# A change to a kernel

A Trainium2 kernel in Tile. Each change is traced through the code before it is run; then its result is given, and at the end why.

## The inputs

From the reference program:

~~~python
D_MODEL = 2048
BATCH = 1
SEQ = 256
DEPTH = 1
MIX_WIDTH = D_MODEL
DIFF_WIDTH = MIX_WIDTH // 2
MLA_WIDTH = MIX_WIDTH - DIFF_WIDTH
DIFF_HEAD_DIM = 64
DIFF_V_DIM = 2 * DIFF_HEAD_DIM
DIFF_HEADS = DIFF_WIDTH // DIFF_V_DIM
DIFF_ROT_DIM = DIFF_HEAD_DIM // 4
ROPE_THETA = 500000.0
LAMBDA_INIT_STD = 0.1
MLA_V_DIM = 128
MLA_HEADS = MLA_WIDTH // MLA_V_DIM
MLA_NOPE_DIM = 128
MLA_ROPE_DIM = 64
MLA_ROPE_THETA = 10000.0
Q_LORA_RANK = D_MODEL // 4
KV_LORA_RANK = D_MODEL // 8
D_FF = 4 * D_MODEL
Q_BLOCK = 128
NORM_EPS = 1e-6
N_MOD = 6
DIFF_Q_COLS = DIFF_HEADS * 2 * DIFF_HEAD_DIM
DIFF_K_COLS = DIFF_HEADS * 2 * DIFF_HEAD_DIM
DIFF_V_COLS = DIFF_HEADS * DIFF_V_DIM
IN_COLS = DIFF_Q_COLS + DIFF_K_COLS + DIFF_V_COLS + Q_LORA_RANK + KV_LORA_RANK + MLA_ROPE_DIM
FOX_HEADS = 8
FOX_HEAD_DIM = 128
FOX_WIDTH = FOX_HEADS * FOX_HEAD_DIM
NSA_HEADS = 8
NSA_KV_GROUPS = 2
NSA_HPG = NSA_HEADS // NSA_KV_GROUPS
NSA_QK_DIM = 192
NSA_V_DIM = 128
CMP_BLOCK = 32
def setup_inputs(seed=0):
    out = dict(first_inputs(seed))
    for name, value in second_inputs(seed + 1).items():
        if name != "x":
            out[name + "_2"] = value
    return out
def setup_inputs(seed=0):
    import zlib
    import numpy as np
    out = dict(_drawn_inputs(seed))
    spreads = {}
    factors = {'g_norm_mix': 8.0,
     'lambda_q1': 200.0,
     'lambda_k1': 64.0,
     'lambda_q2': 8.0,
     'lambda_k2': 8.0,
     'g_diff_sub': 6.597,
     'g_q_a': 8.0,
     'g_kv_a': 8.0,
     'g_norm_ffn': 3.283,
     'norm_attn_2': 5.527,
     'fox_f_bias_2': 64.0,
     'fox_q_gain_2': 8.0,
     'fox_k_gain_2': 8.0,
     'nsa_q_gain_2': 8.0,
     'nsa_kc_gain_2': 8.0,
     'nsa_ks_gain_2': 8.0,
     'nsa_kw_gain_2': 8.0,
     'cmp_pe_k_2': 8.0,
     'cmp_pe_v_2': 42.794,
     'norm_ffn_2': 4.033}
    for name, (base, spread) in spreads.items():
        noise = np.random.default_rng([zlib.crc32(name.encode()), seed]).standard_normal(out[name].shape)
        drawn = base * np.exp(spread * noise) if base else spread * noise
        out[name] = __import__('jax').numpy.asarray(drawn.astype(out[name].dtype))
    for name, factor in factors.items():
        out[name] = (out[name] * factor).astype(out[name].dtype)
    return out
~~~

## The kernel

This version passes the check below. Parts that the changes do not touch are left out, as marked.

~~~python
from contextlib import ExitStack
import numpy as np
import concourse.bass as bass
import concourse.tile as tile
from concourse import mybir
from concourse._compat import with_exitstack
F32 = mybir.dt.float32
F32R = mybir.dt.float32r
BF16 = mybir.dt.bfloat16
I32 = mybir.dt.int32
AF = mybir.ActivationFunctionType
OP = mybir.AluOpType
AX = mybir.AxisListType
P = 128
T = 256
D = 2048
EPS = 1e-6
BIG = 1e30
RAW_BUFS = 6
SPLIT_BUFS = 4
MORE_RAW = 2
def insert(ap, pos, step, n):
    a = [list(d) for d in ap.ap]
    a.insert(pos, [step, n])
    return bass.AP(tensor=ap.tensor, offset=ap.offset, ap=a)
class HL:
    def __init__(self, hi, lo):
        self.hi, self.lo = hi, lo
    def __getitem__(self, idx):
        return HL(self.hi[idx], self.lo[idx])
class Kernel:
    def __init__(self, ctx, tc, a, out, offs):
        self.tc, self.nc, self.a, self.out, self.offs = tc, tc.nc, a, out, offs
        self.ctx = ctx
        pool = lambda name, bufs, **k: ctx.enter_context(tc.tile_pool(name=name, bufs=bufs, **k))
# ... lines 36 to 41 left out
        gap.tile([P, 88], F32, name="gap")
# ... lines 43 to 52 left out
    def acc(self):
        return self.ps_acc.tile([P, 512], F32, tag="acc", name="acc")
    def trp(self):
        return self.ps_tr.tile([P, 512], F32, tag="tr", name="tr")
    def att(self):
        return self.ps_at.tile([P, 512], F32, tag="at", name="at")
    def tiny(self, tag, n, dt=F32, bufs=None):
        return self.sm.tile([P, n], dt, tag=tag, name=tag, bufs=bufs)
    def s(self, name, lo=0, hi=None, rows=P):
        o, n = self.offs[name]
        return self.small[0:rows, o + lo:o + (n if hi is None else hi)]
    def rsqrt(self, ms, n, tag, pool=False):
        v = self.nc.vector
        e = self.nc.gpsimd if pool else v
        ti = self.tiny("rs_i", n, I32)
        v.tensor_scalar(ti, ms.bitcast(I32), 1, None, op0=OP.logical_shift_right)
        y = self.tiny(tag, n)
        v.tensor_scalar(y.bitcast(I32), ti, -1.0, 1597463007.0, op0=OP.mult, op1=OP.add)
        h = self.tiny("rs_h", n)
        v.tensor_scalar(h, ms, -0.5, None, op0=OP.mult)
        t = self.tiny("rs_t", n)
        cols = [slice(i, i + 1) for i in range(n)]
        for _ in range(3):
            if n <= 2:
                for c in cols:
                    e.tensor_scalar(t[:, c], y[:, c], y[:, c], h[:, c], op0=OP.mult, op1=OP.mult)
                for c in cols:
                    e.tensor_scalar(y[:, c], t[:, c], 1.5, y[:, c], op0=OP.add, op1=OP.mult)
            else:
                e.tensor_mul(t, y, y)
                e.tensor_mul(t, t, h)
                if pool:
                    e.tensor_scalar(t, t, 1.5, None, op0=OP.add)
                    e.tensor_mul(y, y, t)
                else:
                    v.scalar_tensor_tensor(y, t, 1.5, y, op0=OP.add, op1=OP.mult)
        return y
    def mean_rsqrt(self, ss, n, count, tag, pool=False):
        ms = self.tiny("ms", n)
        self.nc.vector.tensor_scalar(ms, ss, 1.0 / count, EPS, op0=OP.mult, op1=OP.add)
        return self.rsqrt(ms, n, tag, pool)
    def split(self, dst, src, scale=None):
        if scale is None:
            self.nc.scalar.activation(dst.hi, src, AF.Copy)
            self.nc.vector.tensor_sub(dst.lo, src, dst.hi.bitcast(F32))
        else:
            self.nc.scalar.activation(dst.hi, src, AF.Copy, scale=scale)
            self.nc.vector.scalar_tensor_tensor(dst.lo, src, scale, dst.hi.bitcast(F32),
                                                op0=OP.mult, op1=OP.subtract)
    def hl_tile(self, pool, shape, tag, bufs=None):
        hi = pool.tile(shape, F32R, tag=tag + "h", name=tag + "h", bufs=bufs)
        lo = pool.tile(shape, F32R, tag=tag + "l", name=tag + "l", bufs=bufs)
        return HL(hi, lo)
    def mm3(self, out, x, w, start, stop):
        mm = self.nc.tensor.matmul
        mm(out, lhsT=x.hi, rhs=w.hi, start=start, stop=False)
        mm(out, lhsT=x.hi, rhs=w.lo, start=False, stop=False)
        mm(out, lhsT=x.lo, rhs=w.hi, start=False, stop=stop)
    def T(self, out, in_):
        n = in_.shape[0]
        self.nc.tensor.transpose(out, in_, self.ident[0:n, 0:n])
    def start_stream(self, plan):
        self.plan = plan
        self.dma_ptr = 0
        self.split_ptr = 0
        self.use_ptr = 0
        self.raw = {}
        self.ready = {}
        self.load()
    def load(self):
        while self.dma_ptr < len(self.plan):
            pool = next((p for p in self.raw_pools if self.raw_free[p]), None)
            if pool is None:
                return
            self.raw_free[pool] -= 1
            e = self.plan[self.dma_ptr]
            t = pool.tile([P, 1024], F32, tag="raw", name="raw")
            n = e["nk"] * e["w"]
            self.nc.sync.dma_start(t[:, :n], e["ap"])
            self.raw[self.dma_ptr] = (t, pool)
            self.dma_ptr += 1
    def split_next(self):
        e = self.plan[self.split_ptr]
        nk, n = e["nk"], e["nk"] * e["w"]
        raw, pool = self.raw.pop(self.split_ptr)
        src = raw[:, :n]
        if e["kind"] != "w":
            self.ada_part(e, src)
        else:
            hi = self.whl.tile([P, 1024], F32R, tag="wh", name="wh")
            lo = self.whl.tile([P, 1024], F32R, tag="wl", name="wl")
# ... lines 144 to 149 left out
    def run_ada(self, q):
        while ("shift_m", q) not in self.done or ("scale_m", q) not in self.done:
            self.split_next()
    def split_ahead(self):
        while len(self.ready) < self.ahead and self.split_ptr < len(self.plan):
            self.split_next()
    def get(self):
        self.split_ahead()
        while self.plan[self.use_ptr]["kind"] != "w":
            self.use_ptr += 1
        self.use_ptr += 1
        return self.ready.pop(self.use_ptr - 1)
    def ada_part(self, e, src):
        v = self.nc.vector
        sec, k = e["sec"], e["k"]
        if e["kind"] == "ada_pe":
# ... lines 166 to 171 left out
            if k == 7:
                row = self.junkp.tile([P, 512], F32, tag="junk", name="row")[0:1]
# ... lines 174 to 182 left out
        junk = self.adap.tile([P, 1024], BF16, tag="ajunk", name="ajunk", bufs=1)
# ... lines 184 to 197 left out
    def row_of(self, sec, pool):
        g = pool.tile([P, D], F32, name=sec)
        self.rows(self.mod[sec], g)
        return g
    def rows(self, cols, g, js=range(4)):
        for j in js:
            ps = self.trp()
            for i in range(4):
                kt = j * 4 + i
                self.nc.tensor.matmul(ps[:, i * P:(i + 1) * P],
                                      lhsT=cols[:, kt:kt + 1].to_broadcast([P, P]), rhs=self.ident,
                                      start=True, stop=True)
            self.nc.scalar.activation(g[:, j * 512:(j + 1) * 512], ps, AF.Copy)
    def add(self, gen, delay=1):
        f = [self.now + delay, gen]
        self.fillers.append(f)
        return f
    def advance(self, f):
        try:
            f[0] = self.now + (next(f[1]) or 2)
        except StopIteration:
            self.fillers.remove(f)
    def tick(self):
        self.now += 1
        self.step()
    def step(self):
        n = 0
        for f in list(self.fillers):
            if n == self.budget:
                break
            if f[0] <= self.now and f in self.fillers:
                n += 1
                self.advance(f)
        return n
    def ensure(self, *keys):
        for k in keys:
            start = self.now
            while k not in self.done:
                assert self.fillers and self.now < start + 1000, k
                if not self.step():
                    self.now += 1
    def drain(self):
        while self.fillers:
            if not self.step():
                self.now += 1
    def wait_for(self, *keys):
        while any(k not in self.done for k in keys):
            yield 1
    def linear(self, groups, w, evac, acc=None, first=True, last=True, needs={}):
        acc = acc or [self.acc(), self.acc()]
        n = len(groups)
        for g, xs in enumerate(groups):
            if g in needs:
                self.ensure(needs[g])
            W = self.get()
            for tt in range(2):
                for kk, x in enumerate(xs):
                    self.mm3(acc[tt][:, :w], x[:, tt * P:(tt + 1) * P], W[:, kk, :],
                             start=first and g == 0 and kk == 0,
                             stop=last and g == n - 1 and kk == len(xs) - 1)
                if last and g == n - 1 and evac:
                    evac(acc[tt][:, :w], tt)
            self.tick()
        return acc
    def halves_of(self, X, kts):
        kts = list(kts)
        return [[X[:, kts[i]], X[:, kts[i + 1]]] for i in range(0, len(kts), 2)]
    def setup(self):
# ... lines 266 to 268 left out
        self.small = self.const.tile([P, n], F32, name="small")
        nc.scalar.dma_start(self.small, a["smalls"])
        self.load_x()
        pos_i = self.const.tile([P, 2], I32, name="pos_i")
        nc.scalar.dma_start(pos_i, a["pos"])
        self.ident = self.const.tile([P, P], F32, name="ident")
        self.ones = self.const.tile([P, P], F32, name="ones")
# ... lines 276 to 278 left out
        self.mod = {k: self.const.tile([P, 16], F32, name=k)
                    for k in ("shift_m", "scale_m", "gate_m", "shift_f", "scale_f", "gate_f")}
        c = self.s("c")
        self.silu_row = self.adap.tile([P, D], F32, name="silu_row", bufs=1)
        self.silu_c = self.const.tile([P, 16], F32, name="silu_c")
# ... lines 284 to 286 left out
    def load_x(self):
        self.x = self.xp.tile([P, 2, D], F32, tag="x", name="x")
        for tt in range(2):
            self.nc.scalar.dma_start(self.x[:, tt], self.a["x"][0, tt * P:(tt + 1) * P, :])
    def rope_tables(self, pool):
# ... lines 292 to 297 left out
        ang = pool.tile([P, 2, n], F32, name="ang")
        for tt in range(2):
            v.tensor_scalar(ang[:, tt], inv, posf[:, tt:tt + 1], None, op0=OP.mult)
        k = pool.tile([P, 2, n], F32, name="angk")
        M = 12582912.0
# ... lines 303 to 311 left out
        sn = pool.tile([P, 2, n], F32, name="sn")
# ... lines 313 to 316 left out
        cs = pool.tile([P, 2, n], F32, name="cs")
        nc.scalar.activation(cs, k, AF.Sin)
        self.cos_m = self.const.tile([P, 2, 64], F32, name="cos_m")
        self.sin_m = self.const.tile([P, 2, 64], F32, name="sin_m")
        self.cos_d = self.const.tile([P, 2, 16], F32, name="cos_d")
        self.sin_d = self.const.tile([P, 2, 16], F32, name="sin_d")
# ... lines 323 to 327 left out
    def rope(self, x, cos, sin, slots, tmp):
        v = self.nc.vector
        n = cos.shape[1]
        h = n // 2
        cb = cos[:, None, :].to_broadcast([P, slots, n])
        t1, t2 = tmp[:, 0], tmp[:, 1]
        v.tensor_mul(t1, x, cb)
        v.tensor_mul(t2[:, :, 0:h], x[:, :, h:n], sin[:, None, 0:h].to_broadcast([P, slots, h]))
        v.tensor_mul(t2[:, :, h:n], x[:, :, 0:h], sin[:, None, h:n].to_broadcast([P, slots, h]))
        v.tensor_add(x, t1, t2)
    def sumsq_chunk(self, src, ss):
        junk = self.junkp.tile([P, 512], F32, tag="junk", name="junk")
        self.nc.scalar.activation(junk[:, :src.shape[1]], src, AF.Square, accum_out=ss)
    def x_hat(self, kg, r, xh):
        for tt in range(2):
            self.nc.vector.tensor_scalar(xh[:, tt], self.x[:, tt, kg * 512:(kg + 1) * 512], r[:, tt:tt + 1], None,
                                         op0=OP.mult)
    def x_hat_T(self, b, xh):
        ps = self.trp()
        for i in range(2):
            for tt in range(2):
                self.T(ps[:, i * T + tt * P:i * T + (tt + 1) * P], xh[:, tt, (b * 2 + i) * P:(b * 2 + i + 1) * P])
        return ps.rearrange("p (i t) -> p i t", i=2)
    def modulate(self, A, kt, n, src, which, h):
        for i in range(n):
            k = kt + i
            self.nc.vector.tensor_scalar(h[:, i], src[:, i], self.mod["scale_" + which][:, k:k + 1],
                                         self.mod["shift_" + which][:, k:k + 1], op0=OP.mult, op1=OP.add)
        self.split(A[:, kt:kt + n], h)
    def new_A(self):
        return self.hl_tile(self.ap_, [P, 16, T], "A")
    def lam(self):
# ... lines 360 to 368 left out
        self.neglam = self.const.tile([P, 1], F32, name="neglam")
        nc.vector.tensor_sub(self.neglam, e[:, 1:2], e[:, 0:1])
        nc.vector.tensor_scalar(self.neglam, self.neglam, -0.2, None, op0=OP.add)
        self.g08 = self.const.tile([P, 1], F32, name="g08")
        nc.vector.tensor_scalar(self.g08, self.s("g_diff_sub"), 1.0 - 0.2, None, op0=OP.mult)
    def block1_attention_proj(self):
        nc, v = self.nc, self.nc.vector
        es = ExitStack()
        keep = es.enter_context(self.tc.tile_pool(name="mla", bufs=1))
        qn = keep.tile([P, 8, T], F32, name="qn")
        kn = keep.tile([P, 8, T], F32, name="kn")
        vm = keep.tile([P, 2, 1024], F32, name="vm")
        qr = keep.tile([P, 4, T], F32, name="qr")
        kr = keep.tile([P, 2, T], F32, name="kr")
        v.memset(kr, 0.0)
        pj0 = keep.tile([P, 2, 384], F32, name="pj0")
        pj1 = keep.tile([P, 2, 384], F32, name="pj1")
        sc = -float(192.0 ** -0.5)
        with ExitStack() as e2:
            tp = e2.enter_context(self.tc.tile_pool(name="lat", bufs=1))
            self.junkp = tp
            lat = {}
            def ql_():
                if "ql" not in lat:
                    lat["ql"] = tp.tile([P, 2, 512], F32, tag="ql", name="ql")
                return lat["ql"]
            kv = tp.tile([P, 2, 384], F32, name="kv")
# ... lines 396 to 399 left out
            def ev_q(acc, tt):
                nc.scalar.activation(ql_()[:, tt], acc, AF.Copy)
                self.sumsq_chunk(acc, ssq[:, tt:tt + 1])
# ... lines 403 to 419 left out
            def ev_kv(acc, tt):
                nc.scalar.activation(kv[:, tt, 0:320], acc, AF.Copy)
                self.sumsq_chunk(acc[:, 0:256], ssk[:, tt:tt + 1])
            def ckv_gen():
                yield
                r = self.mean_rsqrt(ssk, 2, 256, "r_k")
                tmp = tp.tile([P, 2, 1, 64], F32, name="kr_tmp")
# ... lines 427 to 443 left out
            def ev_d(acc, tt):
                nc.scalar.activation(pj0[:, tt], acc, AF.Copy)
# ... lines 446 to 458 left out
            A = self.new_A()
            jobs = [([self.acc(), self.acc()], 512, ev_q, cq_gen), ([self.acc(), self.acc()], 320, ev_kv, ckv_gen),
                    ([self.att(), self.att()], 384, ev_d, None)]
            def next_x(q):
                xh = tp.tile([P, 2, 512], F32, tag="ql", name="xh")
                hh = tp.tile([P, 4, T], F32, tag="rtmp", name="hh")
                self.x_hat(q, r, xh)
                for b in range(2):
                    nc.scalar.activation(hh[:, 2 * b:2 * b + 2], self.x_hat_T(b, xh), AF.Copy)
                return hh
# ... lines 469 to 483 left out
            def ev_d1(acc, tt):
                nc.scalar.activation(pj1[:, tt], acc, AF.Copy)
# ... lines 486 to 499 left out
            qrt = tp.tile([P, 2, 512], F32, tag="ql", name="qrt")
            rtmp = tp.tile([P, 2, 8, 64], F32, tag="rtmp", name="rtmp")
            def ev_qr(acc, tt):
                nc.scalar.activation(qrt[:, tt], acc, AF.Copy)
                self.rope(qrt[:, tt].rearrange("p (h d) -> p h d", h=8), self.cos_m[:, tt], self.sin_m[:, tt],
                          8, rtmp)
            self.linear(self.halves_of(cq, range(4)), 512, ev_qr)
            def qr_gen():
                yield
                for b in range(2):
                    ps = self.trp()
                    for i in range(2):
                        for tt in range(2):
                            self.T(ps[:, i * T + tt * P:i * T + (tt + 1) * P],
                                   qrt[:, tt, (b * 2 + i) * P:(b * 2 + i + 1) * P])
                    nc.scalar.activation(qr[:, b * 2:b * 2 + 2], ps.rearrange("p (i t) -> p i t", i=2),
                                         AF.Copy, scale=sc)
                self.done.add("qr")
# ... lines 518 to 539 left out
    def p_transpose_evac(self, blocks, dst, n):
        ps = self.trp()
        rows = blocks[0][1].shape[1]
        for o, b in blocks:
            self.T(ps[0:rows, o:o + b.shape[0]], b)
        self.nc.scalar.activation(dst, ps[0:rows, 0:n], AF.Copy)
    def mla_head(self, h, t, O, wp):
# ... lines 547 to 551 left out
        for tt in range(2):
# ... lines 553 to 555 left out
        E = wp.tile([P, 512], F32, tag="E", name="E", bufs=4)
# ... lines 557 to 559 left out
        for tt in range(2):
# ... lines 561 to 566 left out
        for tt in range(2):
# ... lines 568 to 570 left out
        PT = wp.tile([P, 512], F32, tag="PT", name="PT", bufs=3)
# ... lines 572 to 580 left out
    def diff_head(self, h, pj, O, wp, kab):
        nc, v = self.nc, self.nc.vector
        mm = nc.tensor.matmul
        tmp = wp.tile([P, 2, 4, 16], F32, tag="rt", name="rt", bufs=2)
        for tt in range(2):
# ... lines 586 to 592 left out
        qT = wp.tile([P, T], F32, tag="qT", name="qT", bufs=2)
# ... lines 594 to 600 left out
        for tt in range(2):
            ps = self.att()
            mm(ps, lhsT=qT[:, tt * P:(tt + 1) * P], rhs=kab.rearrange("p c t -> p (c t)"), start=True, stop=True)
            v.tensor_reduce(nm[:, 2 * tt:2 * tt + 2], ps.rearrange("p (t k) -> p t k", t=2), axis=AX.X, op=OP.min)
            pss.append(ps)
        for tt in range(2):
            E = wp.tile([P, 2, T], F32, tag="E", name="E", bufs=4)
# ... lines 608 to 612 left out
        a = wp.tile([P, 2, T], F32, tag="E", name="a", bufs=4)
        r1 = self.tiny("r1", 4)
        w = self.tiny("wl", 2)
        for tt in range(2):
            v.reciprocal(r1[:, 2 * tt:2 * tt + 2], s[:, 2 * tt:2 * tt + 2])
            v.scalar_tensor_tensor(w[:, tt:tt + 1], s[:, 2 * tt:2 * tt + 1], self.neglam, r1[:, 2 * tt + 1:2 * tt + 2],
                                   op0=OP.mult, op1=OP.mult)
            v.scalar_tensor_tensor(a[:, tt], Es[tt][:, 1], w[:, tt:tt + 1], Es[tt][:, 0], op0=OP.mult, op1=OP.add)
        yield 3
        PT = wp.tile([P, 512], F32, tag="PT", name="PT", bufs=3)
# ... lines 623 to 625 left out
        po = self.att()
        ss = self.tiny("ssd", 2)
        for tt in range(2):
            o = po[:, tt * P:(tt + 1) * P]
# ... lines 630 to 632 left out
        on = wp.tile([P, 2, P], F32, tag="on", name="on", bufs=2)
        for tt in range(2):
            nc.scalar.activation(on[:, tt], po[:, tt * P:(tt + 1) * P], AF.Copy, scale=r1[:, 2 * tt:2 * tt + 1])
        for tt in range(2):
            junk = wp.tile([P, P], F32, tag="jk", name="jk", bufs=1)
            nc.scalar.activation(junk, on[:, tt], AF.Square, accum_out=ss[:, tt:tt + 1])
        r = self.mean_rsqrt(ss, 2, 128, "r_d", True)
        yield 3
        for tt in range(2):
            nc.scalar.activation(on[:, tt], on[:, tt], AF.Copy, scale=r[:, tt:tt + 1])
        yield 1
        ps = self.trp()
        for tt in range(2):
# ... lines 646 to 648 left out
    def block1(self):
        nc, v = self.nc, self.nc.vector
        es, mla, A, pj01 = self.block1_attention_proj()
        O = self.xp.tile([P, 16, T], F32, tag="x", name="O")
        wp = es.enter_context(self.tc.tile_pool(name="wp1", bufs=1))
        kabs = []
        for i in range(2):
            k = wp.tile([P, 2, T], F32, name=f"kab{i}")
# ... lines 657 to 659 left out
        pjs = list(pj01) + [wp.tile([P, 2, 384], F32, name=f"pj{i}") for i in (2, 3)]
# ... lines 661 to 668 left out
            def ev(acc, tt):
                nc.scalar.activation(pj[:, tt], acc, AF.Copy)
            self.linear(allk, 384, ev)
            self.add(self.diff_head(h, pj, O, wp, kabs[h % 2]))
        OT = self.new_A()
# ... lines 674 to 679 left out
        gm = wp.tile([P, D], F32, name="gm")
        def gm_gen():
            for j in range(4):
                self.rows(self.mod["gate_m"], gm, [j])
                self.done.add(("gm", j))
                yield 1
        self.add(gm_gen())
        ss = self.tiny("ss8", 8, bufs=2)
        order = [list(range(8, 12)), list(range(12, 16)), list(range(0, 4)), list(range(4, 8))]
        pre = self.halves_of(OT, order[0] + order[1] + order[2])
        post = self.halves_of(OT, order[3])
        def ev(j):
            def f(acc, tt):
                tmp = wp.tile([P, 512], F32, tag="E", name="gtmp", bufs=4)
                c = slice(j * 512, (j + 1) * 512)
                v.tensor_mul(tmp, acc, gm[:, c])
                v.tensor_add(self.x[:, tt, c], self.x[:, tt, c], tmp)
                self.sumsq_chunk(self.x[:, tt, c], ss[:, tt * 4 + j:tt * 4 + j + 1])
            return f
# ... lines 699 to 708 left out
        s2 = self.tiny("ssx", 2)
# ... lines 710 to 713 left out
    def ffn1(self, r):
        nc, v = self.nc, self.nc.vector
        es = ExitStack()
        fp = es.enter_context(self.tc.tile_pool(name="ffn1", bufs=1))
        self.junkp = fp
        A = self.new_A()
        def prep():
            xhs = [fp.tile([P, 2, 512], F32, tag="m", name="xh", bufs=2) for kg in range(2)]
            self.x_hat(0, r, xhs[0])
            for kg in range(4):
                while ("scale_f", kg) not in self.done or ("shift_f", kg) not in self.done:
                    yield 1
                for b in range(2):
                    hh = fp.tile([P, 2, T], F32, tag="rl", name="hh", bufs=2)
                    ps = self.x_hat_T(b, xhs[kg])
                    if b == 0 and kg < 3:
                        if kg > 0:
                            xhs.append(fp.tile([P, 2, 512], F32, tag="m", name="xh", bufs=2))
# ... lines 732 to 738 left out
        f = fp.tile([P, 2, D], F32, name="f")
        def new_mid(c):
            mids[c] = self.hl_tile(fp, [P, 4, T], "mid", bufs=4)
        def ev1(c, m):
            def ev(acc, tt):
                if tt == 0:
                    m.append(fp.tile([P, 2, 512], F32, tag="m", name="m", bufs=2))
                    new_mid(c)
                rl = fp.tile([P, 512], F32, tag="rl", name="rl", bufs=2)
                nc.scalar.activation(rl, acc, AF.Relu)
                v.scalar_tensor_tensor(m[0][:, tt], acc, 0.0, rl, op0=OP.max, op1=OP.mult)
            return ev
        def ff1(c):
            m = []
            self.linear(allk, 512, ev1(c, m))
            self.add(self.mid_gen(m[0], mids[c], ("mid", c)))
        def ff1_start():
            accs = [[self.acc(), self.acc()], [self.acc(), self.acc()], [self.att(), self.att()]]
            for q in range(4):
                for c in range(3):
                    m = []
                    needs = {g: ("h2", min(2 * q + g + 2, 7)) for g in range(2)} if c == 0 else {}
                    if q == 3 and c == 2:
                        self.ensure(("mid", 0))
                    self.linear(allk[2 * q:2 * q + 2], 512, ev1(c, m), acc=accs[c], first=q == 0, last=q == 3, needs=needs)
                    if q == 3:
                        self.add(self.mid_gen(m[0], mids[c], ("mid", c)))
        last = {}
        ss = self.tiny("ssl", 16, bufs=1)
        gf = fp.tile([P, D], F32, name="gfin")
        def ff2(b):
# ... lines 770 to 776 left out
            for j in range(4):
                c = slice(j * 512, (j + 1) * 512)
                def ev(acc, tt):
                    if b == 0:
                        v.tensor_copy(f[:, tt, c], acc)
                        return
                    if b < 7:
                        v.tensor_add(f[:, tt, c], acc, f[:, tt, c])
                        acc = f[:, tt, c]
                    if b >= 6:
                        v.tensor_mul(f[:, tt, c], acc, last["gate"][:, c])
                    if b == 6:
                        v.tensor_add(self.x[:, tt, c], f[:, tt, c], self.x[:, tt, c])
                    if b == 7:
                        v.tensor_add(f[:, tt, c], f[:, tt, c], self.x[:, tt, c])
                        v.tensor_mul(self.x[:, tt, c], f[:, tt, c], gf[:, c])
                        self.sumsq_chunk(f[:, tt, c], ss[:, tt * 4 + j:tt * 4 + j + 1])
                        self.sumsq_chunk(self.x[:, tt, c], ss[:, 8 + tt * 4 + j:8 + tt * 4 + j + 1])
                self.linear(groups, 512, ev, needs={2: ("mid", 2 * b + 1)})
                if b == 7:
# ... lines 797 to 806 left out
        self.r1 = self.const.tile([P, 2], F32, name="r1x")
        self.r12 = self.const.tile([P, 2], F32, name="r12")
        self.add(self.r12_gen(ss), 2)
        self.ensure(*[("z", j) for j in range(3)])
        es.close()
        return last["A"]
    def r12_gen(self, ss):
        v, e = self.nc.vector, self.nc.gpsimd
        s4 = self.tiny("s4", 4)
        v.tensor_reduce(s4, ss.rearrange("p (t j) -> p t j", t=4), axis=AX.X, op=OP.add)
        r1 = self.mean_rsqrt(s4[:, 0:2], 2, D, "r_1", True)
        ms = self.tiny("ms", 2)
        e.tensor_mul(ms, r1, r1)
        e.tensor_mul(ms, ms, s4[:, 2:4])
        e.tensor_copy(self.r1, r1)
        yield 2
        r2 = self.mean_rsqrt(ms, 2, D, "r_2", True)
        e.tensor_mul(self.r12, self.r1, r2)
        self.done.add("r12")
    def mid_gen(self, m, mid, key):
        yield
        for b in range(2):
            ps = self.trp()
            for i in range(2):
                for tt in range(2):
                    self.T(ps[:, i * T + tt * P:i * T + (tt + 1) * P], m[:, tt, (b * 2 + i) * P:(b * 2 + i + 1) * P])
            self.split(mid[:, b * 2:b * 2 + 2], ps.rearrange("p (i t) -> p i t", i=2))
        self.done.add(key)
    def xT_gen(self, A, j, gain, key):
        yield 2
        for b in range(2):
            ps = self.trp()
            for i in range(2):
                kt = j * 4 + b * 2 + i
                for tt in range(2):
                    self.T(ps[:, i * T + tt * P:i * T + (tt + 1) * P], self.x[:, tt, kt * P:(kt + 1) * P])
            for i in range(2):
                kt = j * 4 + b * 2 + i
                self.split(A[:, kt], ps[:, i * T:(i + 1) * T], self.s(gain, kt, kt + 1))
        self.done.add(key)
    def attn_consts(self, pool):
        nc = self.nc
        g, v = nc.gpsimd, nc.vector
        self.triu = pool.tile([P, T], F32, name="triu")
        g.memset(self.triu, 1.0)
        g.affine_select(out=self.triu, in_=self.triu, pattern=[[1, T]], compare_op=OP.is_ge,
                        fill=0.0, base=0, channel_multiplier=-1)
        self.maskn = pool.tile([P, T], F32, name="maskn")
# ... lines 855 to 857 left out
        self.distm = pool.tile([P, T], F32, name="distm")
        g.iota(self.distm, pattern=[[-1, T]], base=P, channel_multiplier=1, allow_small_or_imprecise_dtypes=True)
        g.affine_select(out=self.distm, in_=self.distm, pattern=[[-1, T]], compare_op=OP.is_ge,
                        fill=BIG, base=P, channel_multiplier=1)
        self.distc = pool.tile([P, 2, 15], F32, name="distc")
        g.iota(self.distc, pattern=[[P, 2], [-16, 15]], base=-31, channel_multiplier=1,
               allow_small_or_imprecise_dtypes=True)
        g.affine_select(out=self.distc, in_=self.distc, pattern=[[P, 2], [-16, 15]], compare_op=OP.is_ge,
                        fill=BIG, base=-31, channel_multiplier=1)
    def rms_heads(self, pj, n, heads, key, width):
        v = self.nc.vector
        ss = self.tiny("ssh", 2 * n)
        for tt in range(2):
            for i in range(n):
                junk = self.junkp.tile([P, 192], F32, tag="jk2", name="jk2", bufs=2)
                x = pj[:, tt, i * width:(i + 1) * width]
                v.scalar_tensor_tensor(junk[:, :width], x, 1.0, x, op0=OP.mult, op1=OP.mult,
                                       accum_out=ss[:, tt * n + i:tt * n + i + 1])
        r = self.mean_rsqrt(ss, 2 * n, width, "r_h")
        for tt in range(2):
            for i in range(n):
# ... lines 879 to 895 left out
    def flat_gen(self, src, F, nt, kind, key):
        nc, v = self.nc, self.nc.vector
        yield
        ps = self.trp()
        for g in range(2):
            for tt in range(2):
                self.T(ps[:, g * T + tt * P:g * T + (tt + 1) * P], src[:, tt, g * P:(g + 1) * P])
        pieces = [(ps, 0)]
        if kind == "k":
            ps2 = self.trp()
            for g in range(2):
                for tt in range(2):
                    self.T(ps2[:, g * T + tt * P:g * T + (tt + 1) * P], src[:, tt, 256 + g * P:256 + (g + 1) * P])
        raw = self.junkp.tile([P, nt, 48], F32, tag="Fraw", name="Fraw", bufs=1)
        v.memset(raw, 0.0)
        pe = self.s("pe_" + kind)
        for g in range(2):
            b = ps[:, g * T:g * T + 1]
            v.tensor_tensor(raw[:, 0:32, 32 * g:32 * g + 15],
                            bass.AP(tensor=b.tensor, offset=b.offset, ap=[list(b.ap[0]), [1, 32], [16, 15]]),
                            pe[:, 0:32, None].to_broadcast([P, 32, 15]), op=OP.add)
            if kind == "k":
                for q in range(2):
                    rows = slice(64 * q, 64 * q + 64)
                    b = ps2[rows, g * T + q:g * T + q + 1]
                    v.tensor_tensor(raw[rows, 32:48, 32 * g:32 * g + 15],
                                    bass.AP(tensor=b.tensor, offset=b.offset, ap=[list(b.ap[0]), [2, 16], [16, 15]]),
                                    pe[rows, 32:48, None].to_broadcast([64, 16, 15]), op=OP.add)
        yield
        n = nt // 2
        for i in range(2):
            self.split(F[:, i * n:(i + 1) * n], raw[:, i * n:(i + 1) * n])
        self.done.add(key)
    def compress(self, F, nt):
        acc = self.acc()
        o = acc[0:48, 0:256]
        n = 0
        for t in range(nt // 8):
            for h in range(2):
                W = self.get()
                for kk in range(4):
                    kt = t * 8 + h * 4 + kk
                    self.mm3(o, F[:, kt], W[:, kk, :], kt == 0, kt == nt - 1)
                self.tick()
        return o
    def compress_end(self, o, kind, dst, key):
        nc, v = self.nc, self.nc.vector
        hs = self.junkp.tile([48, 256], F32, tag="hs" + kind, name="hs", bufs=1)
        nc.scalar.activation(hs, o, AF.Silu)
        yield
        hT = self.junkp.tile([P, 2, 48], F32, tag="hT" + kind, name="hT", bufs=1)
# ... lines 947 to 950 left out
        yield
        n = 192 if kind == "k" else 128
        po = self.att()[0:48, 0:n]
        for i in range(2):
# ... lines 955 to 959 left out
        kc = self.junkp.tile([48, 192], F32, tag="kc", name="kc", bufs=1)
        ss = self.tiny("ssc", 1, bufs=1)
# ... lines 962 to 1010 left out
    def nsa_head(self, h, qT, t, O, wp):
# ... lines 1012 to 1018 left out
        nB = wp.tile([P, T], F32, tag="nB", name="nB", bufs=2)
        v.tensor_scalar(nB, self.distm, slope, None, op0=OP.mult)
        nBc = wp.tile([P, 2, 15], F32, tag="nBc", name="nBc", bufs=2)
# ... lines 1022 to 1029 left out
        for tt in range(2):
# ... lines 1031 to 1033 left out
        E = wp.tile([P, 768], F32, tag="En", name="En", bufs=2)
        Ec = wp.tile([P, 2, 15], F32, tag="Ec", name="Ec", bufs=2)
# ... lines 1036 to 1045 left out
        for tt in range(2):
# ... lines 1047 to 1054 left out
        for i, (tt, k) in enumerate(((0, 1), (0, 2), (1, 1), (1, 2), (0, 0), (1, 0))):
# ... lines 1056 to 1060 left out
        PT = []
        for br in range(2):
            pt = wp.tile([P, 384], F32, tag="PTn", name="PTn", bufs=3)
# ... lines 1064 to 1080 left out
    def fox_head(self, h, pj, lf, ci, O, wp):
# ... lines 1082 to 1089 left out
        nB = wp.tile([P, 384], F32, tag="nBf", name="nBf", bufs=2)
# ... lines 1091 to 1097 left out
        qT = wp.tile([P, T], F32, tag="fqT", name="fqT", bufs=2)
        kT = wp.tile([P, T], F32, tag="fkT", name="fkT", bufs=2)
# ... lines 1100 to 1105 left out
        E = wp.tile([P, 384], F32, tag="En", name="Ef", bufs=2)
# ... lines 1107 to 1119 left out
        PT = wp.tile([P, 384], F32, tag="PTn", name="PTf", bufs=3)
        self.p_transpose_evac([(0, E[:, T:384]), (P, E[:, 0:P]), (T, E[:, P:T])], PT, 384)
        yield
        po = self.att()
        mm(po[:, 0:T], lhsT=pj[:, 0, 256:384], rhs=PT[:, 0:T], start=True, stop=False)
        mm(po[:, P:T], lhsT=pj[:, 1, 256:384], rhs=PT[:, T:384], start=False, stop=True)
        self.split(O[:, h], po[:, 0:T])
        self.done.add(("fox", h))
    def block2(self, A):
        nc, v = self.nc, self.nc.vector
        es = ExitStack()
        bp = es.enter_context(self.tc.tile_pool(name="b2", bufs=1))
        ea = ExitStack()
        kp = ea.enter_context(self.tc.tile_pool(name="b2a", bufs=1))
        self.attn_consts(kp)
        kcat = kp.tile([96, 2, 2, 2, 2, P], F32, name="kcat")
        kcT = kp.tile([96, 2, 48], F32, name="kcT")
        vsw = [kp.tile([P, 2, T], F32, name=n) for n in ("vs", "vw")]
        vcp = kp.tile([P, P], F32, name="vcp")
        nc.gpsimd.memset(vcp, 0.0)
        gates = kp.tile([P, 2, 24], F32, name="nsa_gates")
        lf = kp.tile([P, 2, 8], F32, name="lf")
        ci = kp.tile([P, 2, 8], F32, name="ci")
        self.nqg = kp.tile([P, 2], F32, name="nqg")
        v.tensor_scalar(self.nqg, self.s("nsa_q_gain"), -float(192.0 ** -0.5), None, op0=OP.mult)
        self.fqg = kp.tile([P, 1], F32, name="fqg")
        v.tensor_scalar(self.fqg, self.s("fox_q_gain"), -float(128.0 ** -0.5), None, op0=OP.mult)
        self.w2 = {"k": kp.tile([P, 2, 192], F32, name="w2k"), "v": kp.tile([P, 2, 128], F32, name="w2v")}
        for k in "kv":
            nc.scalar.dma_start(self.w2[k], self.a["w2_" + k])
        allk = self.halves_of(A, range(16))
        r12 = self.r12
        with ExitStack() as ec:
            cp = ec.enter_context(self.tc.tile_pool(name="cmp", bufs=1))
            self.junkp = cp
            Fk = self.hl_tile(bp, [P, 48, 48], "O2")
            kcs = cp.tile([P, 2, 512], F32, name="kcs")
            def ev_kc(acc, tt):
                nc.scalar.activation(kcs[:, tt, 0:256], acc[:, 0:256], AF.Copy, scale=r12[:, tt:tt + 1])
                for dup in range(2):
                    nc.scalar.activation(
                        kcs[:, tt, 256:512].rearrange("p (g u d) -> p g u d", g=2, u=2)[:, :, dup],
                        acc[:, 256:384].rearrange("p (g d) -> p g d", g=2), AF.Copy, scale=r12[:, tt:tt + 1])
            self.linear(allk, 384, ev_kc, needs={6: ("z", 3), 7: "r12"})
            for tt in range(2):
                v.tensor_scalar(self.x[:, tt], self.x[:, tt], self.r1[:, tt:tt + 1], None, op0=OP.mult)
            self.add(self.flat_gen(kcs, Fk, 48, "k", "Fk"))
            vcs = cp.tile([P, 2, 288], F32, name="vcs")
            def ev_vc(acc, tt):
                nc.scalar.activation(vcs[:, tt], acc, AF.Copy, scale=r12[:, tt:tt + 1])
                v.tensor_add(vcs[:, tt, 256:264], vcs[:, tt, 256:264], self.s("fox_f_bias"))
            def gate_gen():
                yield
                z = self.tiny("lsz", 16, bufs=1)
                v.tensor_copy(z.rearrange("p (t h) -> p t h", t=2), vcs[:, :, 256:264])
                self.log_sigmoid(z, lf.rearrange("p t h -> p (t h)"), 16)
                nc.scalar.activation(gates, vcs[:, :, 264:288], AF.Exp, scale=-1.0)
                v.tensor_scalar(gates, gates, 1.0, None, op0=OP.add)
                v.reciprocal(gates, gates)
                yield
                ps = self.att()
                mm = nc.tensor.matmul
                mm(ps[:, 0:8], lhsT=self.triu[:, 0:P], rhs=lf[:, 0], start=True, stop=True)
                mm(ps[:, 8:16], lhsT=self.triu[:, P:T], rhs=lf[:, 0], start=True, stop=False)
                mm(ps[:, 8:16], lhsT=self.triu[:, 0:P], rhs=lf[:, 1], start=False, stop=True)
                v.tensor_copy(ci.rearrange("p t h -> p (t h)"), ps[:, 0:16])
                self.done.add("ci")
            self.linear(allk, 288, ev_vc)
            self.add(gate_gen())
            for br, (nm, gain) in enumerate((("ks", "nsa_ks_gain"), ("kw", "nsa_kw_gain"))):
                pj = cp.tile([P, 2, 384], F32, tag="pjk", name="pjk", bufs=2)
                def ev(acc, tt):
                    nc.scalar.activation(pj[:, tt], acc, AF.Copy, scale=r12[:, tt:tt + 1])
                self.linear(allk, 384, ev)
                self.add(self.key_gen(pj, kcat, br, gain, nm))
# ... lines 1195 to 1199 left out
            def ev_v(acc, tt):
                for br in range(2):
                    nc.scalar.activation(vsw[br][:, tt], acc[:, br * T:(br + 1) * T], AF.Copy, scale=r12[:, tt:tt + 1])
            self.linear(allk, 512, ev_v)
            self.ensure("Fv")
# ... lines 1205 to 1208 left out
        wp = ea.enter_context(self.tc.tile_pool(name="wp2", bufs=1))
        self.junkp = wp
        O = self.hl_tile(bp, [P, 16, T], "O2")
        pczs = [[wp.tile([P, 2, 48], F32, name=f"pcz{g}{i}") for i in range(2)] for g in range(2)]
        pcts = [wp.tile([P, T], F32, name=f"pct{i}") for i in range(2)]
        for t in pczs[0] + pczs[1] + pcts:
            v.memset(t, 0.0)
        for hp in range(4):
            pj = wp.tile([P, 2, 384], F32, tag="pj2", name="pj2", bufs=3)
            def ev(acc, tt):
                nc.scalar.activation(pj[:, tt], acc, AF.Copy, scale=r12[:, tt:tt + 1])
            if hp:
                self.linear(allk, 384, ev)
            else:
                for tt in range(2):
                    ev(held[tt][:, :384], tt)
            if hp >= 2:
                self.ensure(("nsa", 2 * hp - 4), ("nsa", 2 * hp - 3))
            qTs = [wp.tile([96, 2, T], F32, tag="nqT", name="nqT", bufs=4) for i in range(2)]
# ... lines 1228 to 1232 left out
        for h in range(8):
            pj = wp.tile([P, 2, 384], F32, tag="pj2", name="pj2", bufs=3)
            def ev(acc, tt):
                nc.scalar.activation(pj[:, tt], acc, AF.Copy, scale=r12[:, tt:tt + 1])
            if h >= 2:
                self.ensure(("fox", h - 3) if h >= 3 else ("nq", 3))
            self.linear(allk, 384, ev)
            self.add(self.fox_head(h, pj, lf, ci, O, wp))
# ... lines 1241 to 1244 left out
        mp = eg.enter_context(self.tc.tile_pool(name="merge", bufs=1))
        M = self.hl_tile(mp, [P, 16, T], "M")
        foxk = self.halves_of(O, range(8))
        nsak = self.halves_of(O, range(8, 16))
        for j in range(4):
            m = mp.tile([P, 2, 512], F32, tag="mm", name="mm", bufs=2)
            for i, ks in enumerate((foxk, nsak)):
                sg = mp.tile([P, 2, 512], F32, tag="sg", name="sg", bufs=1)
                def ev_g(acc, tt):
                    nc.scalar.activation(sg[:, tt], acc, AF.Sigmoid, scale=r12[:, tt:tt + 1])
                def ev_u(acc, tt):
                    if i == 0:
                        v.tensor_mul(m[:, tt], acc, sg[:, tt])
                    else:
                        v.tensor_mul(sg[:, tt], acc, sg[:, tt])
                        v.tensor_add(m[:, tt], m[:, tt], sg[:, tt])
                if i or j:
                    self.linear(allk, 512, ev_g)
                else:
                    for tt in range(2):
                        ev_g(held[tt], tt)
                self.linear(ks, 512, ev_u)
            self.add(self.mid_gen(m, M[:, 4 * j:4 * j + 4], ("merged", j)))
        A2 = self.new_A()
        ss = self.tiny("ss8", 8, bufs=2)
        self.junkp = mp
        mk = self.halves_of(M, range(16))
        for j in range(4):
            c = slice(j * 512, (j + 1) * 512)
            def ev(acc, tt):
                v.tensor_add(self.x[:, tt, c], acc, self.x[:, tt, c])
                self.sumsq_chunk(self.x[:, tt, c], ss[:, tt * 4 + j:tt * 4 + j + 1])
            self.linear(mk, 512, ev, needs={2 * i: ("merged", i) for i in range(4)} if j == 0 else {})
            self.add(self.xT_gen(A2, j, "norm_ffn", ("x4", j)))
        r = self.const.tile([P, 2], F32, name="r_ffn2")
        def r_gen():
            s2 = self.tiny("ssx", 2)
            v.tensor_reduce(s2, ss.rearrange("p (t j) -> p t j", t=2), axis=AX.X, op=OP.add)
            nc.gpsimd.tensor_copy(r, self.mean_rsqrt(s2, 2, D, "r_f2", True))
            self.done.add("r_ffn2")
            yield
        self.add(r_gen(), 2)
# ... lines 1287 to 1290 left out
    def ffn2(self, A, r):
        nc, v = self.nc, self.nc.vector
        es = ExitStack()
        fp = es.enter_context(self.tc.tile_pool(name="ffn2", bufs=1))
        allk = self.halves_of(A, range(16))
        mids = {}
        def up(c):
            m = fp.tile([P, 2, 512], F32, tag="m2", name="m2", bufs=2)
            mid = self.hl_tile(fp, [P, 4, T], "mid2", bufs=4)
            mids[c] = mid
            def ev_g(acc, tt):
                nc.scalar.activation(m[:, tt], acc, AF.Silu, scale=r[:, tt:tt + 1])
            def ev_u(acc, tt):
                v.scalar_tensor_tensor(m[:, tt], acc, r[:, tt:tt + 1], m[:, tt], op0=OP.mult, op1=OP.mult)
            self.linear(allk, 512, ev_g, needs={6: ("x4", 3), 7: "r_ffn2"} if c == 0 else {})
            self.linear(allk, 512, ev_u)
            self.add(self.mid_gen(m, mid, ("mid2", c)))
        def down(cs, last):
            self.ensure(*[("mid2", c) for c in cs])
            groups = []
            for c in cs:
                groups += self.halves_of(mids.pop(c), range(4))
            for j in range(4):
                cc = slice(j * 512, (j + 1) * 512)
                def ev(acc, tt):
                    v.tensor_add(self.x[:, tt, cc], acc, self.x[:, tt, cc])
                    if last:
                        nc.scalar.dma_start(self.out[0, tt * P:(tt + 1) * P, cc], self.x[:, tt, cc])
                self.linear(groups, 512, ev)
        up(0)
        up(1)
        for b in range(5):
            up(2 * b + 2)
            down([2 * b, 2 * b + 1], False)
            if 2 * b + 3 < 11:
                up(2 * b + 3)
        down([10], True)
        es.close()
    def make_plan(self):
        a = self.a
        def tiles(name, nk, w, idx=None):
            ap = a[name]
            return [{"kind": "w", "ap": ap[i], "nk": nk, "w": w}
                    for i in (idx if idx is not None else range(ap.shape[0]))]
        def ada(sec, js=range(4)):
            kind = "ada_pe" if sec == "shift_m" else "ada"
            return [{"kind": kind, "sec": sec, "j": j, "k": k, "nk": 2, "w": 512, "ap": a["ada_" + sec][j * 8 + k]}
                    for j in js for k in range(8)]
        def mix(main, side, n_main, n_side):
            out = []
            while main or side:
                out += main[:n_main] + side[:n_side]
                main, side = main[n_main:], side[n_side:]
            return out
        def even(main, side):
            out, k = [], 0
            for i, t in enumerate(main):
                out.append(t)
                n = (i + 1) * len(side) // len(main)
                out += side[k:n]
                k = n
            return out
        cols = lambda name, c, n=8: tiles(name, 2, 512, range(c * n, (c + 1) * n))
        mod = lambda q: mix(ada("scale_m", [q]), ada("shift_m", [q]), 1, 1)
# ... lines 1355 to 1398 left out
    def run(self, stop=None):
        with ExitStack() as es:
            self.adap = es.enter_context(self.tc.tile_pool(name="adap", bufs=2))
            with self.tc.tile_pool(name="wraw2", bufs=MORE_RAW) as more:
# ... lines 1403 to 1408 left out
            A = self.ffn1(r)
# ... lines 1410 to 1412 left out
def insert2(s, step):
    a = s[:, 0:1]
    return bass.AP(tensor=a.tensor, offset=a.offset, ap=[list(a.ap[0]), [step, s.shape[1] // step]])
@with_exitstack
def body(ctx: ExitStack, tc: tile.TileContext, a, out, offs):
    Kernel(ctx, tc, a, out, offs).run()
def layout(inp):
    f = lambda n: np.asarray(inp[n])
    L = lambda n: f(n)[0]
    def pack(w, cols, kpg):
        K = w.shape[0]
        t = []
        for c in cols:
            b = w[:, c].reshape(K // (kpg * P), kpg, P, -1).transpose(0, 2, 1, 3)
            t.append(b.reshape(b.shape[0], P, -1))
        return np.ascontiguousarray(np.concatenate(t, 0))
    def chunks(n, w, start=0):
        return [np.arange(start + i * w, start + (i + 1) * w) for i in range(n)]
    cat = np.concatenate
    A = {}
# ... lines 1433 to 1455 left out
    def kmajor(w):
        t = pack(w, chunks(4, 512), 2)
        n = t.shape[0] // 4
        return np.ascontiguousarray(t.reshape(4, n, P, -1).transpose(1, 0, 2, 3).reshape(4 * n, P, -1))
# ... lines 1460 to 1486 left out
    def add(name, m):
        nonlocal n
        m = np.asarray(m)
        if m.shape[0] < P:
            m = cat([m, np.zeros((P - m.shape[0], m.shape[1]), m.dtype)], 0)
        S.append(m)
        offs[name] = (n, m.shape[1])
        n += m.shape[1]
# ... lines 1495 to 1522 left out
def kernel(**inputs):
# ... lines 1524 to 1528 left out
    for name, v in arrays.items():
        a[name] = nc.dram_tensor(name, v.shape, mybir.dt.from_np(v.dtype), kind="ExternalInput").ap()
    out = nc.dram_tensor("out_0_dram", (1, T, D), F32, kind="ExternalOutput").ap()
# ... lines 1532 to 1536 left out
~~~

## The check

Each version is built for the chip and then run in the instruction-level simulator with its race detector on. The run must end, and the outputs must be finite and agree with the reference within bounds. A version can fail by a data race, a semaphore race, a deadlock, NaN or inf, wrong values, a read of memory that it has not written, or a refusal by the build. The simulator fills memory that was never written with NaN and refuses most reads of bytes that still belong to an earlier tile. Tile gives a tile its slot at its first write; tiles of one tag take their slots in the order in which the code first writes them, while other ready work may be reordered; a deadlock over slots is found when the kernel is built.

## Change 1, to the kernel above

~~~diff
--- before.py
+++ after.py
@@ -61,36 +61,14 @@
     def s(self, name, lo=0, hi=None, rows=P):
         o, n = self.offs[name]
         return self.small[0:rows, o + lo:o + (n if hi is None else hi)]
-    def rsqrt(self, ms, n, tag, pool=False):
-        v = self.nc.vector
-        e = self.nc.gpsimd if pool else v
-        ti = self.tiny("rs_i", n, I32)
-        v.tensor_scalar(ti, ms.bitcast(I32), 1, None, op0=OP.logical_shift_right)
+    def rsqrt(self, ms, n, tag):
         y = self.tiny(tag, n)
-        v.tensor_scalar(y.bitcast(I32), ti, -1.0, 1597463007.0, op0=OP.mult, op1=OP.add)
-        h = self.tiny("rs_h", n)
-        v.tensor_scalar(h, ms, -0.5, None, op0=OP.mult)
-        t = self.tiny("rs_t", n)
-        cols = [slice(i, i + 1) for i in range(n)]
-        for _ in range(3):
-            if n <= 2:
-                for c in cols:
-                    e.tensor_scalar(t[:, c], y[:, c], y[:, c], h[:, c], op0=OP.mult, op1=OP.mult)
-                for c in cols:
-                    e.tensor_scalar(y[:, c], t[:, c], 1.5, y[:, c], op0=OP.add, op1=OP.mult)
-            else:
-                e.tensor_mul(t, y, y)
-                e.tensor_mul(t, t, h)
-                if pool:
-                    e.tensor_scalar(t, t, 1.5, None, op0=OP.add)
-                    e.tensor_mul(y, y, t)
-                else:
-                    v.scalar_tensor_tensor(y, t, 1.5, y, op0=OP.add, op1=OP.mult)
+        self.nc.gpsimd.tensor_scalar(y, ms, -0.5, None, op0=OP.pow)
         return y
-    def mean_rsqrt(self, ss, n, count, tag, pool=False):
+    def mean_rsqrt(self, ss, n, count, tag):
         ms = self.tiny("ms", n)
         self.nc.vector.tensor_scalar(ms, ss, 1.0 / count, EPS, op0=OP.mult, op1=OP.add)
-        return self.rsqrt(ms, n, tag, pool)
+        return self.rsqrt(ms, n, tag)
     def split(self, dst, src, scale=None):
         if scale is None:
             self.nc.scalar.activation(dst.hi, src, AF.Copy)
@@ -636,7 +614,7 @@
         for tt in range(2):
             junk = wp.tile([P, P], F32, tag="jk", name="jk", bufs=1)
             nc.scalar.activation(junk, on[:, tt], AF.Square, accum_out=ss[:, tt:tt + 1])
-        r = self.mean_rsqrt(ss, 2, 128, "r_d", True)
+        r = self.mean_rsqrt(ss, 2, 128, "r_d")
         yield 3
         for tt in range(2):
             nc.scalar.activation(on[:, tt], on[:, tt], AF.Copy, scale=r[:, tt:tt + 1])
@@ -811,17 +789,17 @@
         es.close()
         return last["A"]
     def r12_gen(self, ss):
-        v, e = self.nc.vector, self.nc.gpsimd
+        v = self.nc.vector
         s4 = self.tiny("s4", 4)
         v.tensor_reduce(s4, ss.rearrange("p (t j) -> p t j", t=4), axis=AX.X, op=OP.add)
-        r1 = self.mean_rsqrt(s4[:, 0:2], 2, D, "r_1", True)
+        r1 = self.mean_rsqrt(s4[:, 0:2], 2, D, "r_1")
         ms = self.tiny("ms", 2)
-        e.tensor_mul(ms, r1, r1)
-        e.tensor_mul(ms, ms, s4[:, 2:4])
-        e.tensor_copy(self.r1, r1)
+        v.tensor_mul(ms, r1, r1)
+        v.tensor_mul(ms, ms, s4[:, 2:4])
+        v.tensor_copy(self.r1, r1)
         yield 2
-        r2 = self.mean_rsqrt(ms, 2, D, "r_2", True)
-        e.tensor_mul(self.r12, self.r1, r2)
+        r2 = self.mean_rsqrt(ms, 2, D, "r_2")
+        v.tensor_mul(self.r12, self.r1, r2)
         self.done.add("r12")
     def mid_gen(self, m, mid, key):
         yield
@@ -1280,7 +1258,7 @@
         def r_gen():
             s2 = self.tiny("ssx", 2)
             v.tensor_reduce(s2, ss.rearrange("p (t j) -> p t j", t=2), axis=AX.X, op=OP.add)
-            nc.gpsimd.tensor_copy(r, self.mean_rsqrt(s2, 2, D, "r_f2", True))
+            v.tensor_copy(r, self.mean_rsqrt(s2, 2, D, "r_f2"))
             self.done.add("r_ffn2")
             yield
         self.add(r_gen(), 2)
~~~

### Trace

1. Hunks, in order.
   - `rsqrt`: drops `pool`, tiles `rs_i`, `rs_h`, `rs_t` and the three Newton rounds. It keeps `y = self.tiny(tag, n)` and writes it once with `self.nc.gpsimd.tensor_scalar(y, ms, -0.5, None, op0=OP.pow)`.
   - `mean_rsqrt`: drops `pool`; the Vector write of `ms` stays.
   - `diff_head`: the call loses `True`; tag `r_d`, n = 2.
   - `r12_gen`: two calls lose `True`; four products or copies go from GpSimd to Vector. It touches `ms`, `s4`, `self.r1`, `self.r12`.
   - `r_gen` in `block2`: the copy into `r` goes from GpSimd to Vector; tag `r_f2`.
   - No PSUM bank, DRAM tensor, index or hand-made semaphore is altered.

2. Question: does the new line compute the same number? The old path has y0 = 1597463007 − (bits >> 1), h = −0.5·ms, t = y·y·h, then (t + 1.5)·y. One round is y(1.5 − 0.5·ms·y²), the Newton step for 1/√ms. Three rounds converge close to fp32 rounding. The new path is ms^(−0.5), the same function. With ms = 4 both give 0.5; with ms = 1e-6 both give about 1000. The exponent sits in scalar position 1 and the tensor in position 0, so by the form of `tensor_scalar` used elsewhere (`ms.bitcast(I32), 1` under `logical_shift_right`) it is tensor op scalar: base ms, exponent −0.5. The swapped reading, (−0.5)^ms, would need a reverse flag and none is given. The value agrees.

3. Question: can the base be zero or negative, where a power gives inf or NaN? `tensor_scalar(ms, ss, 1.0 / count, EPS, op0=OP.mult, op1=OP.add)` with EPS = 1e-6 makes ms at least 1e-6 for a sum of squares. The printed sums come from `AF.Square` with `accum_out`, from `x*1.0*x` in `rms_heads`, or from `tensor_reduce` adds of such sums. In `r12_gen` the second base is r1·r1·s4[:, 2:4]/2048 + 1e-6, again positive. For `ssc` in `compress_end`, 48 rows are computed and the lines that fill or slice it are left out. The parent's `ti` and `h` lines read every row of `ms`, as does the new line, so the set of rows read does not grow. No new NaN arises from the printed lines.

4. Question: is the operand legal on GpSimd? `y` and `ms` are [P, n] F32 in SBUF from `self.sm`, since `tiny` takes from `self.sm` and `rsqrt` never receives a PSUM tile on a printed line. The Trainium skill's PSUM page bars GpSimd from PSUM; that bar is not touched. Output and input are both float32 and no low-precision accumulation is involved. The single-operator form with `None` was already written for this engine as `e.tensor_scalar(t, t, 1.5, None, op0=OP.add)`. Whether GpSimd takes `pow` is something the Trainium skill does not say; GpSimd is described as software loops on DSP cores, which neither proves nor denies it. This remains an open risk of refusal, with no line showing one.

5. Question: who writes `ms` before the power reads it? Vector writes all n columns of `ms` over all 128 partitions in `mean_rsqrt`, then GpSimd reads the same [P, n]. That is a cross-engine RAW which Tile sees through the tile's access history. `y` is fully written by the one instruction: n columns, P rows. Every reader, such as `r[:, tt:tt + 1]` in `diff_head` or `x_hat`, takes columns below n. No unwritten byte is exposed.

6. GpSimd neighbours. The Trainium skill's GPSIMD page warns that consecutive Pool instructions are not a barrier between cores when one reads partitions another core wrote. The power reads and writes the same partition, so core k stays inside 16k..16k+15, and its input comes from Vector behind a wait. The warning does not bite.

7. `r12_gen` by hand. `ss` holds 16 columns; `"p (t j) -> p t j", t=4` gives [P, 4, 4], and the reduction gives s4 [P, 4]. First `mean_rsqrt` reads s4 columns 0 and 1, allocates `ms` number one, and GpSimd writes r1. Then `ms` number two is written by `v.tensor_mul(ms, r1, r1)`: Vector waits for GpSimd. The next, `v.tensor_mul(ms, ms, s4[:, 2:4])`, is an in-place elementwise product on Vector, followed by `v.tensor_copy(self.r1, r1)`. After the yield `mean_rsqrt(ms, ...)` allocates `ms` number three and reads number two; r2 arrives from GpSimd, and `v.tensor_mul(self.r12, self.r1, r2)` ends it. Vector's same-engine RAW on `ms` is not safe by queue order alone on the chip (the Trainium skill's Vector page warns that DRAIN does not make it safe), but Tile generates every semaphore here and the whole body stands outside any critical section.

8. Slots for tag `ms`. The order of first writes is one, two, three, as before. Number three is written while number two is still its source, so two slots are needed; the parent needed exactly that too. Number one's last reader used to be the `h` line; now it is the power, which waits only on number one itself. So its release depends on nothing later. Between the yield, other generators may take `ms` tiles, each released by its own power. The allocation pattern of `ms` is unchanged and no cycle is made.

9. Slots for the result tags. `y` used to be first written by Vector and now by GpSimd. An older tile of tag `r_d` is released by the two ACT copies `scale=r[:, tt:tt + 1]`. Those depend on `on` and on their own `r`, not on a later GpSimd instruction. GpSimd waiting on that release stalls the work queued after it and the readers of its result, and `r_d` in the parent also fed GpSimd Newton steps. For `r_h`, `r_k` and the like GpSimd is new, yet its printed further work is constants (`attn_consts`) and the `vcp` memset, written in program order ahead of heads that use them. No circular wait shows.

10. `r_gen`: `v.tensor_copy(r, ...)` reads [P, 2] from GpSimd's result and writes `r_ffn2`; `ffn2` consumes it after `7: "r_ffn2"` has been met in `needs`. The write is issued before the key is added, so readers trace after it.

11. Removed names: `e` in `r12_gen` has no remaining use in the printed body, and `nc` in `r_gen` is still defined by `block2`. Printed calls to `mean_rsqrt` now carry four arguments after self: `ckv_gen`, `rms_heads`, `diff_head`, `r12_gen`, `r_gen`. Calls in left-out lines (such as those in `cq_gen` and `compress_end`) cannot be checked for a leftover flag. Space shrinks by three small tags; the vanished `rs_*` tags leave no reader.

12. Weighing: dataflow, values, slots and shapes all close. The riskiest new access is the GpSimd power on `ms`; its data is secured by the Vector write with `EPS` in `mean_rsqrt`. What stays open is acceptance of `pow` on that engine, a possible build refusal rather than a shown one. The forecast is a pass.

Verdict before the run: it passes the check (chance of passing: 80 in 100).

### Result

The version was refused by the build.

~~~text
AssertionError: tensor_scalar on nc.gpsimd: op0=pow and op1=bypass must each be one of bypass, add, subtract, mult, max, min, is_equal, is_gt, is_ge, is_le, is_lt, the Pool engine's TENSOR_SCALAR op set (neuron-cc: NCC_IXCG966 "Instruction engine check failed (Pool)"; a bit-vector op pair is a Vector-engine-only form there, NCC_IBIR766). not_equal and the bit-vector ops run on nc.vector.tensor_scalar; divide, pow, mod and abs_max on neither engine's tensor_scalar
  line 629, in block1: es, mla, A, pj01 = self.block1_attention_proj()
  line 436, in block1_attention_proj: r = self.mean_rsqrt(s2, 2, D, "r_mix")
  line 71, in mean_rsqrt: return self.rsqrt(ms, n, tag)
  line 66, in rsqrt: self.nc.gpsimd.tensor_scalar(y, ms, -0.5, None, op0=OP.pow)
~~~

## Trying a fix

The build refuses `self.nc.gpsimd.tensor_scalar(y, ms, -0.5, None, op0=OP.pow)`: `pow` is outside the Pool op set, and the message adds that Vector's `tensor_scalar` refuses it too. Moving the line to Vector is therefore no cure. Step 4 left this acceptance open, but found no fault. The first call reached is the one tagged `r_mix`, traced before any other norm, through lines 436, 71 and 66. Change 1 brought in that line for three Newton rounds. The repair must supply 1/sqrt(ms) with accepted operations: `AF.Sqrt` on ScalarE, then Vector's `reciprocal`, as the Trainium skill's page "ScalarE: Activation LUTs" advises. Placed inside `rsqrt`, it serves every caller and keeps the dropped flag, `rs_*` tiles and Vector moves. No other printed line uses `pow`.

~~~diff
--- before.py
+++ after.py
@@ -64,5 +64,6 @@
     def rsqrt(self, ms, n, tag):
         y = self.tiny(tag, n)
-        self.nc.gpsimd.tensor_scalar(y, ms, -0.5, None, op0=OP.pow)
+        self.nc.scalar.activation(y, ms, AF.Sqrt)
+        self.nc.vector.reciprocal(y, y)
         return y
     def mean_rsqrt(self, ss, n, count, tag):
~~~

Neither patched instruction uses `pow`. For ms = 4 they give 2, then 0.5; EPS keeps the base at 1e-6 or more. Tile orders Vector's write of `ms`, the square root and the in-place reciprocal. No tile is added, so the space total stays at that of change 1. Remaining risks are one more activation table set, square-root accuracy against the bounds, and a leftover flag or other fault in left-out lines that the refusal hid. A pass is likely. Chance of passing: 87 in 100.

The patched version passed the check.

The run confirms that the build accepts `AF.Sqrt` and `reciprocal` for every `mean_rsqrt` call and that the outputs stay in bounds; the patched version was not run on a chip. The patch cures the fault. It gives up the single GpSimd instruction, but keeps the rest of the change. One wording is off, "as the Trainium skill's page "ScalarE: Activation LUTs" advises": that page puts the reciprocal first and the square root second.

## Why change 1 failed

An operator in `tensor_scalar` has to belong to the set that the builder accepts for the named engine. The rule comes from the build's message, and shapes, values and slots play no part in it. Before the change, the shift stood on Vector and the Newton rounds used only `mult` and `add` in `tensor_scalar`, which both engines took.

On a chip. The build refuses this version, so no program exists and nothing reaches a chip.

The trace in hindsight. Step 4 met the deciding line and left it open: "This remains an open risk of refusal, with no line showing one." Its precedent, `e.tensor_scalar(t, t, 1.5, None, op0=OP.add)`, shows at most `add` on that engine; it stands in the branch for n above 2, and every printed call with `True` has n = 2. Step 12 then forecast a pass over an operator whose legality nothing had closed.

The printed code gave a hint: the parent spends a shift, a seed and three Newton rounds on what one `pow` would do, and its GpSimd `tensor_scalar` calls use only `mult` and `add`, with the shift kept on `v`. That suggests a restricted set without stating it.

Steps 2 and 7 hold, on the value and on the order of the Vector chain. The patched version keeps that chain and passes, which fits step 7; no run computed the `pow` of step 2.

To carry over. When a change puts a new ALU operator on an engine, check that operator against the engine's own set for that instruction; a precedent with `add` or `mult` says nothing about `pow`. In this builder `pow` is refused in `tensor_scalar` on GpSimd and, by the message, on Vector too.
